# A change to a kernel

A Trainium2 kernel in raw Bass. Each change is traced through the code before it is run; then its result is given, and at the end why.

## The inputs

From the reference program:

~~~python
D_MODEL = 1024
BATCH = 1
SEQ = 256
DEPTH = 1
GRID_W = 64
CTX_LEN = 256
N_HEADS = 4
D_KEY = D_MODEL // 2
D_VAL = D_MODEL
HEAD_K = D_KEY // N_HEADS
HEAD_V = D_VAL // N_HEADS
DECAY_RANK = 16
DECAY_TAU = 16.0
CHUNK = 64
D_CONV = D_MODEL
CONV_W = 3
D_FF = ((-(-8 * D_MODEL // 3)) + 255) // 256 * 256
EPS = 1e-6
IN_SPLITS = (D_KEY, D_KEY, D_VAL, D_VAL, 2 * DECAY_RANK, D_CONV, D_CONV, D_CONV, D_MODEL, D_MODEL)
N_IN = sum(IN_SPLITS)
Q_BLOCK = 128
D_FF_2 = 2816
FFN_RES_WEIGHT = 0.5
ADA_SUBLAYERS = 3
ADA_WIDTH = ADA_SUBLAYERS * 3 * D_MODEL
MLA_HEADS = 8
MLA_Q_RANK = 256
MLA_KV_RANK = 128
MLA_NOPE = 64
MLA_ROPE = 32
MLA_V = 64
ROPE_THETA = 10000.0
CA_HEADS = 8
CA_HEAD_DIM = 64
CA_LEFT_CHUNKS = 8
CA_BAND = CA_LEFT_CHUNKS + 1
MAX_REL_DIST = 256
CA_WIDTH = CA_HEADS * CA_HEAD_DIM
MLA_OUT_WIDTH = MLA_HEADS * MLA_V
W_IN_COLS = MLA_Q_RANK + MLA_KV_RANK + MLA_ROPE + 3 * CA_WIDTH + 2 * D_MODEL
NEG_INF = -1e30
_drawn_inputs = setup_inputs
def setup_inputs(seed=0):
    out = dict(first_inputs(seed))
    for name, value in second_inputs(seed + 1).items():
        if name != "x":
            out[name + "_2"] = value
    return out
def setup_inputs(seed=0):
    import zlib
    import numpy as np
    out = dict(_drawn_inputs(seed))
    spreads = {}
    factors = {'ctx': 2.909,
     'c_ctx': 4.092,
     'b_ada': 4.261,
     'g_mix': 6.292,
     'w_dec_up': 3.168,
     'b_dec': 38.377,
     'g_head': 64.0,
     'g_ffn': 29.118,
     'g_final': 2.794,
     'mla_q_norm_2': 8.0,
     'mla_kv_norm_2': 3.252,
     'rel_bias_2': 4.617,
     'ffn2_norm_2': 3.999}
    for name, (base, spread) in spreads.items():
        noise = np.random.default_rng([zlib.crc32(name.encode()), seed]).standard_normal(out[name].shape)
        drawn = base * np.exp(spread * noise) if base else spread * noise
        out[name] = __import__('jax').numpy.asarray(drawn.astype(out[name].dtype))
    for name, factor in factors.items():
        out[name] = (out[name] * factor).astype(out[name].dtype)
    return out
~~~

## The kernel

This version passes the check below. Parts that the changes do not touch are left out, as marked.

~~~python
import math
from contextlib import ExitStack
import concourse.bass as bass
from concourse import mybir
F32 = mybir.dt.float32
F32R = mybir.dt.float32r
U32 = mybir.dt.uint32
I32 = mybir.dt.int32
ALU = mybir.AluOpType
ACT = mybir.ActivationFunctionType
AX = mybir.AxisListType
P = 128
D = 1024
T = 256
TT = T // P
KD = D // P
EPS = 1e-6
# ... lines 18 to 24 left out
NOPE, ROPE, VD = 64, 32, 64
HR = ROPE // 2
QH = NOPE + ROPE
NEG = -1e30
QR, KVR = 256, 128
UC = 256
# ... lines 31 to 49 left out
    banks, held, before = [], {}, []
# ... lines 51 to 53 left out
        elif kind in DUAL:
            b = [4, 7] if n % 2 == 0 else [5, 6]
        elif kind in ("uq", "ukv"):
            b = [0, 1, 2, 3]
        elif kind in ("bra", "brb"):
# ... lines 59 to 86 left out
ADA = []
# ... lines 88 to 101 left out
NORM_UNITS = {2: (4, 8), 3: (16, 20), 4: (28, 32), 5: (40, 44)}
VEC = {"g_mix": 0, "g_ffn": 8, "ffn1_norm_2": 16, "mix_norm_2": 24, "ffn2_norm_2": 32,
# ... lines 104 to 107 left out
PARTIAL = {2: 0, 5: 2}
BROWS = 48 + 72
ADA2_STEP = [1, 3, 5, 7, 9, 11, 12, 13, 14, 15, 16, 17]
def build(nc, a, out):
    with ExitStack() as ctx:
        def sb(name, shape, dt=F32):
            return ctx.enter_context(nc.sbuf_tensor(name, shape, dt))
        def sem(name):
            return ctx.enter_context(nc.semaphore(name))
        X = sb("X", [P, TT, D])
# ... lines 118 to 129 left out
        bank = [twin[i // 2][:, i % 2, :] for i in range(8)]
        def at(kb, words):
            return arena[:, int(kb * KB):int(kb * KB) + words]
# ... lines 133 to 153 left out
        scale = cols(2, KD)
        ss = cols(16)
        rstd = cols(16)
        part8 = cols(8)
        oss = cols(8)
        orstd = cols(8)
        one = cols(1)
        mhalf = cols(4)
# ... lines 162 to 168 left out
        ctxX = at3(64, TT, D)
# ... lines 170 to 179 left out
        on = v_l
# ... lines 181 to 208 left out
        XN = at3(24, TT, D)
        HF = at3(32, KD, T)
        sum_rows = HF[:, KD - 2:KD, :].rearrange("p k t -> p (k t)")
        sF = at(40, 512)
        hF = at(42, 512)
        yF = [at(44 + 2 * n, 512) for n in range(4)]
        aF, bF = at(60, 512), at(62, 512)
        xg = at3(44, TT, D)
# ... lines 217 to 222 left out
        Pb = [at(40, 512), at(42, 512)]
# ... lines 224 to 228 left out
        Ur = at(64, 2048)
# ... lines 230 to 283 left out
        as_mm = sem("as_mm")
        as_rows = sem("as_rows")
        as_turn = sem("as_turn")
        as_done = sem("as_done")
        gr_mm = sem("gr_mm")
        gr_done = sem("gr_done")
        x_ready = sem("x_ready")
# ... lines 291 to 296 stand in the diff
        hhi_done = sem("hhi_done")
        hlo_done = sem("hlo_done")
        zd_mm = sem("zd_mm")
# ... lines 300 to 346 left out
        sqg_piece = sem("sqg_piece")
        out_act = sem("out_act")
# ... lines 349 to 377 left out
        frs_done = sem("frs_done")
# ... lines 379 to 382 left out
        stored = sem("stored")
# ... lines 384 to 404 left out
        def cview(w, c0, n=UC):
            return w.rearrange("(k p) n -> p k n", p=P)[:, :, c0:c0 + n]
        def unit_source(kind, n):
# ... lines 408 to 414 left out
            if kind in first:
                w, c0 = first[kind]
# ... lines 417 to 426 left out
        def ada_source(n):
            blk, c0 = ADA[n - n % 2]
# ... lines 429 to 431 left out
        tok = "o (t p) d -> p (o t) d"
        block = ctx.enter_context(nc.Block())
        @block.sync
        def _(sp):
            def load_unit(u, kind, n):
                src, k, w = unit_source(kind, n)
                if u >= RING:
                    sp.wait_ge(lo_ready, u - RING + 1)
                dst = raw[ring(u)][:, 0:k * w].rearrange("p (k w) -> p k w", k=k)
                sp.dma_start(dst, src).then_inc(landed[ring(u)], 16)
            def load_ada(n):
                sp.wait_ge(*ada_done(n - 1))
                sp.dma_start(ada_half, ada_source(n)).then_inc(ada_landed, 16)
            def load_ffn(f):
# ... lines 446 to 449 left out
                def load(u, i, src, k):
                    sp.wait_ge(lo_ready, lin(3, i, u - RING + 1))
                    sp.dma_start(raw[ring(u)][:].rearrange("p (k w) -> p k w", k=k), src)\
# ... lines 453 to 456 left out
                def step(i):
                    cs = slice(UC * i + UC, UC * i + 2 * UC)
                    load(u0 + 2, i, w_in[:, :, cs], KD)
# ... lines 460 to 473 left out
            for s, name in enumerate(("c", "c_ctx", "c_2")):
                src = a[name] if name == "c_ctx" else a[name].rearrange("o n -> (o n)")
                sp.dma_start(craw[:, s, :], src.rearrange("(p k) -> p k", k=KD)).then_inc(c_in, 16)
            def load_start(j):
                sp.dma_start(ada0[j], a["w_ada"][0].rearrange("(p k) n -> p k n", k=KD)[:, :, UC * j:UC * j + UC])\
                    .then_inc(start_ada[j], 16)
            def load_quarter(q):
                ks = slice(2 * q, 2 * q + 2)
                sp.dma_start(dd_w[:, ks, :], unit_source("dd", 0)[0][:, ks, :]).then_inc(start_w[q], 16)
                sp.dma_start(raw[1][:, 2 * UC * q:2 * UC * q + 2 * UC].rearrange("p (k w) -> p k w", k=2),
                             unit_source("k", 0)[0][:, ks, :]).then_inc(start_w[q], 16)
            sp.dma_start(ctxX, a["ctx"].rearrange(tok, p=P)).then_inc(x_in[0], 16)
            sp.dma_start(X[:], a["x"].rearrange(tok, p=P)).then_inc(x_in[1], 16)
            for name, r0 in VEC.items():
                v = a[name]
                n = math.prod(v.shape) // P
                src = bass.AP(tensor=v.tensor, offset=0, ap=[[P, n], [1, P]])
                sp.dma_start(vrows[r0:r0 + n, :], src).then_inc(vec_in, 16)
            for name, r0, n in (("b_ada", 0, 48), ("b_ada_2", 48, 72)):
                src = bass.AP(tensor=a[name].tensor, offset=0, ap=[[P, n], [1, P]])
                sp.dma_start(brows[r0:r0 + n, :], src).then_inc(vec_in, 16)
# ... lines 495 to 500 left out
            for u, (kind, n) in enumerate(P1):
                if u >= 2:
                    load_unit(u, kind, n)
                if (kind, n) == ("gla_out", 0):
                    sp.wait_ge(on_done, 8)
                    sp.dma_start(Xr, a["x"].rearrange(tok, p=P)).then_inc(xr_in, 16)
            load_ffn(0)
            sp.wait_ge(x_ready, 2)
            for q, name in enumerate(("g_final", "final_norm_2")):
                if q == 0:
                    sp.dma_start(finrow[q], a[name].partition_broadcast(P)).then_inc(fin_in, 16)
            rb = a["rel_bias_2"]
            sp.dma_start(Ur, bass.AP(tensor=rb.tensor, offset=129 * H2, ap=[[H2, P], [1, T * H2]])).then_inc(u_in, 16)
            sp.dma_start(posi.bitcast(I32), a["positions_2"].rearrange("o (t p) -> p (o t)", p=P),
# ... lines 515 to 518 left out
            load_ffn(2)
            sp.wait_ge(x_ready, 6)
            sp.dma_start(finrow[1], a["final_norm_2"].partition_broadcast(P)).then_inc(fin_in, 16)
            yv = out.rearrange(tok, p=P)
# ... lines 523 to 535 stand in the diff
            return 2 * n + q + 1 if q < 2 else 2 * q + n + 1
        def norm_bank(n, b):
            return {0: (1, 2, 1, 2), 1: (4, 7, 4, 7), 2: (5, 6, 7, 2), 5: (4, 6, 7, 2)}.get(n, (4, 5, 6, 2))[b]
        def column_bank(n):
            return 7 if n == 4 else 0
# ... lines 541 to 580 left out
        def _(pool):
            n_chain = [0]
            def link(ins):
                n_chain[0] += 1
                ins.then_inc(pool_chain, 1)
                pool.wait_ge(pool_chain, n_chain[0])
            def root(dst, src, width):
                link(nc.gpsimd.tensor_scalar(dst, src, 1.0 / width, EPS, ALU.mult, ALU.add))
                return nc.gpsimd.tensor_tensor(dst, dst, mhalf[:, 0:dst.shape[1]], ALU.pow)
            def gate_bias(r):
# ... lines 591 to 598 stand in the diff
                    pool.wait_ge(sq_done, c + 1)
                    root(rstd[:, c:c + 1], ss[:, c:c + 1], D).then_inc(rstd_done, 1)
            def split_norm(n):
                pool.wait_ge(part_done, 1 if n == 2 else 2)
                p0 = PARTIAL[n]
                part = ss[:, p0:p0 + TT]
                link(nc.gpsimd.tensor_scalar(part, part, EPS, None, ALU.add))
# ... lines 606 to 642 stand in the diff
                else:
                    pool.wait_ge(start_cols, 4)
                    pool.wait_ge(unit_used, 1)
                pool.dma_start(ada_half, ada_source(n)).then_inc(ada_landed_p, 16)
            nc.gpsimd.memset(ada_flat[:, 0:KD * 32], 0.0).then_inc(c_zero, 1)
            nc.gpsimd.memset(mhalf, -0.5)
# ... lines 649 to 666 left out
            norm(0)
            norm(1)
# ... lines 669 to 688 left out
            for f in range(HR):
                ins = nc.gpsimd.memset(inv[:, f:f + 1], float(10000.0 ** (-2.0 * f / ROPE)))
            ins.then_inc(inv_done, 1)
            pool.wait_ge(u_in, 16)
            for h in range(H2):
# ... lines 694 to 700 stand in the diff
                pool.wait_ge(act_evac, EV2[j][1])
                root(rs2[:, 2 * j:2 * j + 2], ss2[:, 2 * j:2 * j + 2], w).then_inc(lat_rs, 1)
            for n in range(ADA_P2, len(ADA)):
                if n > ADA_P2:
# ... lines 705 to 711 stand in the diff
            def link(ins):
                n_chain[0] += 1
                ins.then_inc(act_chain, 1)
                act.wait_ge(act_chain, n_chain[0])
            def run(o, i, f=ACT.Copy, **kw):
                return nc.scalar.activation(o, i, f, **kw)
# ... lines 718 to 724 left out
            def squares(n):
                for t in range(TT):
                    c = 2 * n + t
                    if n < 2:
                        act.wait_ge(x_in[n], 16)
                        run(wlo[1 + n][:, D * t:D * t + D], (ctxX if n == 0 else X)[:, t, :], ACT.Square,
                            accum_out=ss[:, c:c + 1]).then_inc(sq_done, 1)
                        continue
                    act.wait_ge(x_ready, (0 if n == 2 else 4) + t + 1)
                    run(XN[:, t, D - UC:D], X[:, t, D - UC:D], ACT.Square, scale=float(D) ** -0.5,
                        accum_out=ss[:, c:c + 1]).then_inc(sq_done, 1)
            def partial_squares(n):
                act.wait_ge(x_part, 3 if n == 2 else 6)
                for t in range(TT):
# ... lines 739 to 744 stand in the diff
                        j, cs = 2 * t + x, slice(512 * x, 512 * x + 512)
                        act.wait_ge(x_piece, 4 * f + j + 1)
                        run(XN[:, t, cs], X[:, t, cs], ACT.Square, scale=float(D) ** -0.5,
# ... lines 748 to 761 stand in the diff
                               bias=shift[:, 0, k:k + 1], scale=scale[:, 0, k:k + 1])
                for k in range(KD):
                    if k % 4 < 2:
# ... lines 765 to 770 left out
            def start_quarter(q):
                h, ks = start_h[1][q], slice(2 * q, 2 * q + 2)
                act.wait_ge(start_mod, q + 1)
                act.wait_ge(tr_done, start_turned(0, q))
                for m in range(2):
                    k = 2 * q + m
                    ins = run(h[:, m, :], bank[norm_bank(0, q)][:, T * m:T * m + T], ACT.Identity,
                              bias=shift[:, 1, k:k + 1], scale=scale[:, 1, k:k + 1])
# ... lines 779 to 783 left out
            def start_split(q):
                cs = slice(2 * UC * q, 2 * UC * q + 2 * UC)
                act.wait_ge(start_w[q], 32)
                ins = run(whi[1][:, cs], raw[1][:, cs])
# ... lines 788 to 794 left out
            def evac1(u):
# ... lines 796 to 799 left out
                two = slice(2 * n, 2 * n + 2)
# ... lines 801 to 803 left out
                elif kind == "k":
                    run(kT1[:, two, :], b3[0])
                    run(kTc[:, two, :], b3[1]).then_inc(act_evac, 1)
                elif kind == "v":
                    run(v_l[:, :, UC * n:UC * n + UC], b3[0])
                    run(v_c[:, :, UC * n:UC * n + UC], b3[1]).then_inc(act_evac, 1)
                elif kind == "q":
                    run(qT1[:, two, :], b3[0], scale=float(HK) ** -0.5).then_inc(act_evac, 1)
                elif kind in ("cb", "cc"):
# ... lines 813 to 815 left out
                elif kind == "conv_out":
                    run(yT[:, two, :], b3[0]).then_inc(act_evac, 1)
                elif kind == "g":
# ... lines 819 to 821 left out
                elif kind in ("ga", "gb"):
# ... lines 823 to 827 left out
                elif kind == "gla_out":
                    act.wait_ge(mg_done, n + 1)
                    run(A_hi[:, two, :], (T0, T1)[n % 2].rearrange("p (m t) -> p m t", m=2)).then_inc(mghi_done, 1)
            def conv_tap(n):
                act.wait_ge(dve_evac, EV1[P1.index(("ch", n))][1])
                for m in range(2):
                    c = VEC["w_conv"] + KD + 2 * n + m
                    ins = run(yS[:, T * m:T * m + T], uS[:, T * m:T * m + T], scale=vec[:, c:c + 1])
# ... lines 836 to 853 left out
            def decays(g):
# ... lines 855 to 858 left out
                run(E[:, :, lo] if d == 0 else E[:, :, hi], R[:, :, hi] if d == 0 else R[:, :, lo], ACT.Exp,
                    scale=1.0 / 16).then_inc(ex_done, 1)
# ... lines 861 to 863 left out
                run(Lb[g], Ml[g % 2], ACT.Exp, scale=-1.0 / 16).then_inc(eq_done, 1)
# ... lines 865 to 912 left out
            def ffn(f):
                u0, n0 = BASE_FFN[f], NF * f
                def cross_part(i, u, b, o, done):
                    act.wait_ge(unit_used, lin(3, i, u))
                    run(pair3(o), twin[b // 2][:, :, T:2 * T]).then_inc(done, 1)
# ... lines 918 to 940 left out
            def second():
                def evac2(n2):
# ... lines 943 to 966 left out
                    if kind == "ukv":
                        for t in range(TT):
                            for x in range(2):
                                src = bank[2 * t + x][:].rearrange("p (h d) -> p h d", h=4)
                                run(kf[:, t, 4 * x:4 * x + 4, 0:NOPE], src[:, :, 0:NOPE])
                                dst = vm[:, t, 4 * x * VD:(4 * x + 4) * VD].rearrange("p (h d) -> p h d", h=4)
# ... lines 973 to 981 left out
                for n2 in range(N2):
# ... lines 983 to 985 left out
                    if n2 == 3:
# ... lines 987 to 992 left out
                        run(latF[:, 2, :], bank[7][:, 0:T], scale=vec[:, c:c + 1]).then_inc(lat_f, 1)
                        act.wait_ge(lat_f, 1)
                        run(B_hi[:, 0:3, :], latF).then_inc(lat_hi, 1)
                    for half in range(2):
                        g = head_group(n2, half)
                        if g is not None:
                            act.wait_ge(qk_tr, g + 1)
                            dst = (qT2 if g < 4 else kT2)[0:QH, 2 * (g % 4):2 * (g % 4) + 2, :]
                            run(dst, bank[6 + g % 2][0:QH, :].rearrange("p (h t) -> p h t", h=2)).then_inc(qk_sb, 1)
                        slot = job_slot(n2, half)
                        if slot is not None and slot < NJ:
# ... lines 1004 to 1008 left out
                            for x, h in enumerate(heads):
                                v = Pb[j % 2][:, K * x:K * x + K]
                                ins = run(v, v, ACT.Exp, bias=mx[:, j % 2, x:x + 1], scale=-1.0,
# ... lines 1012 to 1082 left out
            modulate(4)
            second()
            squares(5)
            modulate(5)
# ... lines 1087 to 1095 stand in the diff
                return nc.tensor.matmul(o, l, r, start=start, stop=stop, **kw)
            def three(o, w, x, stat_w, first, last, **kw):
                (wh, wl), (xh, xl) = w, x
                for j, (p, q) in enumerate(((wh, xh), (wh, xl), (wl, xh))):
# ... lines 1100 to 1102 left out
            def step_product(u, o, x, half, token_major, k, start, w0=None, check=True):
# ... lines 1104 to 1106 left out
                ms = slice(P * half, P * half + P)
                if token_major:
                    w, xx = (wh[:, k, :], wl[:, k, :]), (x[0][:, k, ms], x[1][:, k, ms])
                else:
                    ws = ms if w0 is None else slice(w0, w0 + P)
# ... lines 1112 to 1130 left out
            def norm(n):
                src = norm_source(n)
                r = n - 1
                if n == 3:
                    pe.wait_ge(x_piece, 1)
                shift_and_scale(n, column_bank(n))
                if n == 4:
                    pe.wait_ge(x_piece, 6)
# ... lines 1139 to 1150 stand in the diff
                            ins = nc.tensor.transpose(bank[norm_bank(n, b)][:, c:c + P], src[:, t, P * k:P * k + P],
                                                      ident)
                        if t == TT - 1:
                            ins.then_inc(tr_done, 1)
                if n in (3, 4):
                    pe.wait_ge(x_piece, 4 * (n - 2))
                else:
                    pe.wait_ge(x_ready, 1 if n == 2 else 5)
                gate_half(r, 1)
# ... lines 1160 to 1167 left out
            def shift_and_scale(n, b):
# ... lines 1169 to 1172 left out
                ins.then_inc(as_mm, 1)
            def turn_sums(n, b):
                pe.wait_ge(as_rows, n - 1)
                for m in range(4):
                    ins = nc.tensor.transpose(bank[b][:, P * m:P * m + P], sum_rows[:, P * m:P * m + P], ident)
                ins.then_inc(as_turn, 1)
# ... lines 1179 to 1182 left out
            def decay_products(g0):
# ... lines 1184 to 1189 left out
                for g in (g0, g0 + 1):
                    d, p, order = gla_pass(g)
                    for h in range(2):
                        for i in range(4):
                            r, c = slice(32 * i, 32 * i + 32), HK * (2 * p + h)
# ... lines 1195 to 1197 left out
            def turn_keys(g, src, done):
                src = pair3(src)
                for t in range(TT):
                    for h in range(2):
                        c = P * (2 * t + h)
                        ins = nc.tensor.transpose(bank[g][:, c:c + P], src[:, h, P * t:P * t + P], ident)
                ins.then_inc(done, 1)
# ... lines 1205 to 1215 left out
            def chunk_states(*blocks):
                pe.wait_ge(kt_sb, 4)
                for p in range(2):
                    for h in range(2):
                        for d, n in blocks:
# ... lines 1221 to 1223 left out
                            rows = slice(off, off + CH)
# ... lines 1225 to 1228 left out
            def scores(g):
# ... lines 1230 to 1233 left out
                for h in range(2):
                    for c in range(NC):
                        for x in range(2):
                            js = CH * c + CH // 2 * x
                            i0, ni = (CH * c, CH) if x == d else (js, CH // 2)
                            r0, c0 = js % P, P * (2 * (c // 2) + h) + i0 % P
# ... lines 1240 to 1300 left out
            def ffn(f):
# ... lines 1302 to 1328 left out
                def down(u, i, m, first, last):
# ... lines 1330 to 1334 left out
                    for t in range(TT):
                        for x in range(2):
                            for k in range(2):
                                ts, cs = slice(P * t, P * t + P), slice(512 * x, 512 * x + 512)
# ... lines 1339 to 1360 left out
            def second():
# ... lines 1362 to 1408 left out
                for n2, (kind, n) in enumerate(P2):
# ... lines 1410 to 1414 left out
                    if kind in ("uq", "ukv"):
# ... lines 1416 to 1420 left out
                        for t in range(TT):
                            ts = slice(P * t, P * t + P)
                            for x in range(2):
                                cs = slice(x * w // 2, (x + 1) * w // 2)
# ... lines 1425 to 1429 left out
                    elif kind in ("bra", "brb"):
# ... lines 1431 to 1435 left out
                        for m in range(4):
                            if m == 2 and n == 0 and not kk:
                                wait_banks(n2, BEFORE2[n2][1:], EV2)
                            for k in range(4):
                                if m == 0 and n == 0 and k % 2 == 0:
                                    pe.wait_ge(olo_done, 2 * kk + k // 2 + 1)
                                cs = slice(P * m, P * m + P)
# ... lines 1443 to 1469 left out
            def after_half(n2, half, job, out_group):
# ... lines 1471 to 1482 left out
                if g is not None:
# ... lines 1484 to 1492 left out
                    src = qf if g < 4 else kf
# ... lines 1494 to 1521 left out
            def start_turn(n, *quarters):
                src = norm_source(n)
                for t in range(TT):
                    pe.wait_ge(xn_done, 2 * n + t + 1)
# ... lines 1526 to 1567 left out
            pe.wait_ge(vec_in, 16 * (len(VEC) + 2))
# ... lines 1569 to 1594 left out
            for u, (kind, n) in enumerate(P1):
# ... lines 1596 to 1605 left out
                for half in range(2):
# ... lines 1607 to 1613 left out
                    elif (kind, n) == ("mix_out", 3):
# ... lines 1615 to 1629 left out
            norm(2)
            ffn(0)
            norm(3)
            ffn(1)
            norm(4)
            second()
            norm(5)
            ffn(2)
        @block.vector
        def _(dve):
            n_chain = [0]
            def link(ins):
                n_chain[0] += 1
                ins.then_inc(dve_chain, 1)
                dve.wait_ge(dve_chain, n_chain[0])
            def tt(o, x, y, op):
                return nc.vector.tensor_tensor(o, x, y, op)
            def ts(o, x, s1, s2, op0, op1=ALU.bypass):
                if s2 is None:
                    return nc.vector.tensor_scalar(o, x, s1, None, op0)
                return nc.vector.tensor_scalar(o, x, s1, s2, op0, op1)
# ... lines 1651 to 1659 left out
            def split_part(u, part):
                dve.wait_ge(hi_ready, u + 1)
                cs = slice(0, 3 * UC) if part == 0 else slice(3 * UC, KD * UC)
                ins = rest(wlo[ring(u)][:, cs], raw[ring(u)][:, cs], whi[ring(u)][:, cs])
                if part:
                    ins.then_inc(lo_ready, 1)
            def adapt(n):
                m, h, g = n - n % 2, n % 2, 2 * ADA[n][0]
                dst = acc[:, UC * ada_pos(m):UC * ada_pos(m) + 2 * UC]
                dve.wait_ge(*ada_landing(n))
                for k in range(4):
                    c = c3[:, 4 * h + k, g:g + 1]
                    if h or k:
                        dve.wait_ge(ada_mac, KD * ada_order(n) + 2 * k)
                        ins = stt(dst, ada_half[:, k, :], c, dst, ALU.mult, ALU.add)
                    else:
                        ins = ts(dst, ada_half[:, k, :], c, None, ALU.mult)
                    ins.then_inc(ada_mac, 2)
            def columns(n, b, gain, bias0, src):
                dve.wait_ge(as_turn, n - 1)
                for s in src:
                    sums = bank[b][:].rearrange("p (m x g w) -> p x g m w", m=4, x=2, g=2)[:, :, :, :, 0]
                    def by4(v):
                        return v.rearrange("p (g m) -> p g m", m=4)
                    tt(by4(shift[:, s, :]), sums[:, 0], by4(bcol[:, bias0:bias0 + KD]), ALU.add)
                    link(tt(by4(scale[:, s, :]), sums[:, 1], by4(bcol[:, bias0 + KD:bias0 + 2 * KD]), ALU.add))
                    ins = stt(scale[:, s, :], scale[:, s, :], 1.0, vec[:, gain:gain + KD], ALU.add, ALU.mult)
                ins.then_inc(as_done, 1)
            def gate_row(r):
                dve.wait_ge(gr_in, 16 * (r + 1))
                dve.wait_ge(gr_mm, r + 1)
                for x in range(2):
# ... lines 1692 to 1703 stand in the diff
            def start_columns(q):
                k = slice(2 * q, 2 * q + 2)
                v = bank[3][:, T:T + P].rearrange("p (x k s) -> p x s k", x=2, k=2)[:, :, 0:2, :]
# ... lines 1707 to 1714 left out
                link(tt(scale[:, :, k], v[:, 1], bcol[:, c:c + 2].unsqueeze(1).to_broadcast(both), ALU.add))
                g = VEC["g_mix"] + 2 * q
                stt(scale[:, :, k], scale[:, :, k], 1.0, vec[:, g:g + 2].unsqueeze(1).to_broadcast(both),
                    ALU.add, ALU.mult).then_inc(start_mod, 1)
            def start_quarter(q):
                ks = slice(2 * q, 2 * q + 2)
# ... lines 1721 to 1723 left out
                for m in range(2):
                    k = 2 * q + m
                    ins = ts(start_h[0][q][:, m, :], bank[norm_bank(1, q)][:, T * m:T * m + T],
                             scale[:, 0, k:k + 1], shift[:, 0, k:k + 1], ALU.mult, ALU.add)
# ... lines 1728 to 1731 left out
            def start_split(q):
                cs = slice(2 * UC * q, 2 * UC * q + 2 * UC)
# ... lines 1734 to 1737 left out
                ins = rest(wlo[1][:, cs], raw[1][:, cs], whi[1][:, cs])
# ... lines 1739 to 1742 left out
            def affine(n, k):
                return ts(HF[:, k, :], bank[norm_bank(n, k // 2)][:, k % 2 * T:k % 2 * T + T],
                          scale[:, 0, k:k + 1], shift[:, 0, k:k + 1], ALU.mult, ALU.add)
# ... lines 1746 to 1766 left out
            def conv(n):
                def tap(j, m):
                    c = VEC["w_conv"] + KD * j + 2 * n + m
# ... lines 1770 to 1828 left out
            def residual(u, n, b, count, old):
                T = (T0, T1)[n % 2].rearrange("p (t d) -> p t d", t=TT)
                cs = slice(UC * n, UC * n + UC)
# ... lines 1832 to 1839 left out
                tt(X[:, :, cs], old[:, :, cs], T, ALU.add).then_inc(x_part, 1)
            def last_residual(u, b, old):
                n = 3
                T3 = T1.rearrange("p (t d) -> p t d", t=TT)
                cs = slice(UC * n, UC * n + UC)
                dve.wait_ge(x_part, 2 if old is Xr else 5)
                for t in range(TT):
# ... lines 1847 to 1856 left out
                    tt(X[:, t, cs], old[:, t, cs], T3[:, t, :], ALU.add).then_inc(x_ready, 1)
# ... lines 1858 to 1931 left out
            def mask_scores(g):
                d, p = divmod(g, 2)
                both = scT[p].rearrange("p a b c -> p (a b c)")
                part = both if d == 0 else Lb[p]
# ... lines 1936 to 1979 left out
            def ffn(f):
# ... lines 1981 to 2021 left out
                for t in range(TT):
                    for x in range(2):
                        j, cs = 2 * t + x, slice(512 * x, 512 * x + 512)
# ... lines 2025 to 2028 left out
                        link(stt(yF[j], bank[j][:], 0.5 if f else 1.0, GR[:, cs], ALU.mult, ALU.mult))
                        tt(X[:, t, cs], X[:, t, cs], yF[j], ALU.add).then_inc(x_piece, 1)
                        if f == 0:
                            dve.wait_ge(x_piece, 4 * f + j + 1)
                            tt(yF[j], X[:, t, cs], finrow[0][:, cs], ALU.mult).then_inc(xg_piece, 1)
            def scaled_rows():
                dve.wait_ge(xg_piece, 4)
                for t in range(TT):
                    dve.wait_ge(frs_done, t + 1)
                    ts(X[:, t, :], xg[:, t, :], rstd[:, 12 + t:13 + t], None, ALU.mult).then_inc(x_ready, 1)
            def output_rows():
                dve.wait_ge(x_piece, 12)
# ... lines 2041 to 2047 stand in the diff
            def angles():
                dve.wait_ge(pos_in, 16)
                dve.wait_ge(inv_done, 1)
                link(nc.vector.tensor_copy(posf, posi.bitcast(I32)))
                for t in range(TT):
                    ins = ts(ang[:, HR * t:HR * t + HR], inv, posf[:, t:t + 1], None, ALU.mult)
                link(ins)
                magic = 12582912.0
                link(ts(nrd, ang, 1.0 / (2 * math.pi), magic, ALU.mult, ALU.add))
                link(ts(nrd, nrd, magic, None, ALU.subtract))
                for part in TURN:
                    link(stt(ang, nrd, -part, ang, ALU.mult, ALU.add))
                link(ts(ang, ang, 3.1415925, -3.1415925, ALU.min, ALU.max))
                link(stt(nrd, ang, -1.0, ang, ALU.mult, ALU.max))
                ts(nrd, nrd, -1.0, math.pi / 2, ALU.mult, ALU.add).then_inc(ang_done, 1)
            def bias_col(n):
                blk, c0 = ADA[NORM_UNITS[n][0]]
                return (0 if blk == 0 else 48) + c0 // P
            def second():
                gate_row(3)
                def evac2(n2):
# ... lines 2069 to 2083 left out
                    if kind == "brb":
                        def merged_low(x):
                            k = slice(4 * n + 2 * x, 4 * n + 2 * x + 2)
# ... lines 2087 to 2089 left out
                        for x in range(2):
# ... lines 2091 to 2094 left out
                            k = slice(4 * n + 2 * x, 4 * n + 2 * x + 2)
# ... lines 2096 to 2108 left out
                    if kind == "out2" and n < 3:
                        residual(u, n, b[0], EV2[n2][1], X)
                    elif kind == "out2":
                        last_residual(u, b[0], X)
# ... lines 2113 to 2131 left out
                def job(j):
# ... lines 2133 to 2139 left out
                    if kind == "mla":
                        ins = ts(s3, b3, -(float(QH) ** -0.5), None, ALU.mult)
                    else:
                        bias = U[:, heads[0]:heads[-1] + 1:2, T - K:T]
                        ins = stt(s3, b3, -(float(VD) ** -0.5), bias, ALU.mult, ALU.subtract)
# ... lines 2145 to 2148 left out
                    nc.vector.tensor_reduce(mx[:, j % 2, 0:nh], s3, AX.X, ALU.min).then_inc(jx_done, 1)
# ... lines 2150 to 2159 left out
                def merge_low(kk, m):
                    k = slice(4 * kk + 2 * m, 4 * kk + 2 * m + 2)
# ... lines 2162 to 2164 left out
                for n2 in range(N2):
# ... lines 2166 to 2174 left out
                    if n2 == 2:
                        for j, (v, w) in enumerate(((qlS, QR), (klS, KVR))):
                            dve.wait_ge(lat_rs, j + 1)
                            dve.wait_ge(act_evac, EV2[j][1])
                            for t in range(TT):
                                ins = ts(v[:, t, 0:w], v[:, t, 0:w], rs2[:, 2 * j + t:2 * j + t + 1], None, ALU.mult)
# ... lines 2181 to 2197 left out
                            heads_out(1, osb2)
                    if n2 in ADA2_STEP:
                        adapt(ADA_P2 + ADA2_STEP.index(n2))
# ... lines 2201 to 2208 stand in the diff
            start_quarter(1)
            start_split(1)
            start_quarter(2)
# ... lines 2212 to 2215 left out
            for u in range(N1):
# ... lines 2217 to 2232 left out
                    n = MOD_STEP[u]
                    adapt(n)
                if P1[u] == ("mix_out", 0):
# ... lines 2236 to 2260 stand in the diff
def turn_parts():
    left, parts = 2 * math.pi, []
    for _ in range(4):
# ... lines 2264 to 2270 left out
INS = ["x", "c", "ctx", "c_ctx", "w_ada", "b_ada", "g_mix", "w_in", "w_dec_up", "b_dec", "g_head", "w_gla_out",
       "w_conv", "w_conv_out", "w_mix_out", "g_ffn", "w_ffn_in", "w_ffn_out", "g_final", "c_2", "positions_2",
       "w_ada_2", "b_ada_2", "ffn1_norm_2", "ffn1_w_in_2", "ffn1_w_out_2", "mix_norm_2", "w_in_2", "mla_q_norm_2",
       "mla_w_uq_2", "mla_kv_norm_2", "mla_w_ukv_2", "rel_bias_2", "w_branch_a_2", "w_branch_b_2", "w_out_2",
       "ffn2_norm_2", "ffn2_w_in_2", "ffn2_w_out_2", "final_norm_2"]
def kernel(**inputs):
# ... lines 2277 to 2281 left out
    for name in INS:
        v = np.ascontiguousarray(inputs[name])
        arrays[f"in_{name}"] = v
        args[name] = nc.dram_tensor(f"in_{name}", v.shape, mybir.dt.from_np(v.dtype), kind="ExternalInput").ap()
    out = nc.dram_tensor("out_0", (1, T, D), F32, kind="ExternalOutput").ap()
# ... lines 2287 to 2289 left out
~~~

## The check

Each version is built for the chip and then run in the instruction-level simulator with its race detector on. The run must end, and the outputs must be finite and agree with the reference within bounds. A version can fail by a data race, a semaphore race, a deadlock, NaN or inf, wrong values, a read of memory that it has not written, or a refusal by the build. The simulator fills memory that was never written with NaN and refuses most reads of bytes that still belong to an earlier tile. The race detector takes semaphore waits and drains, with what follows from them, as order. Queue order serves between TensorE's matmuls and transposes, except in the row-tile case below; on another engine it does not order a compute instruction's write after an earlier compute instruction's read, whatever the distance. It also counts as data races, when nothing orders them, two engines on one PSUM bank and 32-partition quadrant, reads included; two matmuls from different row tiles of one tiling mode into one bank and quadrant; and two Pool instructions in which different Q7 cores both read or both write the same 16 partitions, the cores being counted from each operand's start partition. A wait on an engine's compute instruction covers its earlier compute instructions. Most reads of SBUF or PSUM bytes last written under another tensor's name are refused, padding included.

## Change 1, to the kernel above

~~~diff
--- before.py
+++ after.py
@@ -291,6 +291,8 @@
         sq_done = sem("sq_done")
         rstd_done = sem("rstd_done")
         xn_done = sem("xn_done")
+        xn_act = sem("xn_act")
+        root_done = sem("root_done")
         tr_done = sem("tr_done")
         h_done = sem("h_done")
         h_dve = sem("h_dve")
@@ -523,13 +525,18 @@
             for t in range(TT):
                 sp.wait_ge(out_done, t + 1)
                 sp.dma_start(yv[:, t, 0:512], XN[:, t, 0:512]).then_inc(stored, 16)
-                sp.wait_ge(out_act, t + 1)
-                sp.dma_start(yv[:, t, 512:D], XN[:, t, 512:D]).then_inc(stored, 16)
+                if t == 0:
+                    sp.wait_ge(out_act, 1)
+                    sp.dma_start(yv[:, t, 512:D], XN[:, t, 512:D]).then_inc(stored, 16)
             sp.wait_ge(stored, 64)
         def hidden_part(v, m):
             return v[:, 2 * (m % 3):2 * (m % 3) + 2, :].rearrange("p a b -> p (a b)")
         def norm_source(n):
             return ctxX if n == 0 else X[:] if n == 1 else XN
+        def scaled_count(n, t, half):
+            return 3 * n - 2 + 2 * t + half + 1
+        def root_count(n, t):
+            return {2: 1, 3: 3, 4: 5, 5: 7, 7: 9}[n] + t
         def norm_dest(n):
             return (B_hi, B_lo) if n == 0 else (A_hi, A_lo)
         def start_turned(n, q):
@@ -591,8 +598,9 @@
                 blk, c0 = ADA[GATE_UNITS[r]]
                 b = a["b_ada"] if blk == 0 else a["b_ada_2"]
                 pool.dma_start(GR, b[0, c0:c0 + D].partition_broadcast(P)).then_inc(gr_in, 16)
-            def negative_root(dst, src):
-                return nc.gpsimd.tensor_tensor(dst, src, mhalf[:, 0:dst.shape[1]], ALU.pow)
+            def sum_root(n, t, x, y):
+                c = 2 * n + t
+                return nc.gpsimd.tensor_scalar(rstd[:, c:c + 1], x, y, -0.5, ALU.add, ALU.pow)
             def norm(n):
                 for t in range(TT):
                     c = 2 * n + t
@@ -606,37 +614,31 @@
                 for t in range(TT):
                     c = 2 * n + t
                     pool.wait_ge(sq_done, (4 if n == 2 else 6) + t + 1)
-                    part = ss[:, p0 + t:p0 + t + 1]
-                    link(nc.gpsimd.tensor_tensor(part, part, ss[:, c:c + 1], ALU.add))
-                    negative_root(rstd[:, c:c + 1], part).then_inc(rstd_done, 1)
-            def piece_norm(f, c0, done):
+                    sum_root(n, t, ss[:, c:c + 1], ss[:, p0 + t:p0 + t + 1]).then_inc(root_done, 1)
+            def piece_norm(f, n):
                 for t in range(TT):
                     p = [part8[:, 2 * t + x:2 * t + x + 1] for x in range(2)]
                     pool.wait_ge(sq_piece, 4 * f + 2 * t + 1)
                     link(nc.gpsimd.tensor_scalar(p[0], p[0], EPS, None, ALU.add))
                     pool.wait_ge(sq_piece, 4 * f + 2 * t + 2)
-                    link(nc.gpsimd.tensor_tensor(p[0], p[0], p[1], ALU.add))
-                    negative_root(rstd[:, c0 + t:c0 + t + 1], p[0]).then_inc(done, 1)
+                    sum_root(n, t, p[1], p[0]).then_inc(root_done, 1)
             def twice_norm():
                 for t in range(TT):
                     p = [part8[:, 2 * t + x:2 * t + x + 1] for x in range(2)]
                     g = [part8[:, 4 + 2 * t + x:4 + 2 * t + x + 1] for x in range(2)]
                     q = rstd[:, 12 + t:13 + t]
                     pool.wait_ge(sq_piece, 2 * t + 1)
-                    link(nc.gpsimd.tensor_scalar(p[0], p[0], EPS, None, ALU.add))
-                    link(nc.gpsimd.tensor_scalar(q, p[0], EPS, None, ALU.mult))
+                    link(nc.gpsimd.tensor_scalar(q, p[0], EPS, EPS, ALU.add, ALU.mult))
                     pool.wait_ge(sqg_piece, 2 * t + 1)
                     link(nc.gpsimd.tensor_tensor(g[0], g[0], q, ALU.add))
                     pool.wait_ge(sq_piece, 2 * t + 2)
-                    link(nc.gpsimd.tensor_scalar(q, p[1], EPS, None, ALU.mult))
-                    link(nc.gpsimd.tensor_tensor(g[0], g[0], q, ALU.add))
+                    link(nc.gpsimd.tensor_scalar(g[0], p[1], EPS, g[0], ALU.mult, ALU.add))
                     pool.wait_ge(sqg_piece, 2 * t + 2)
-                    link(nc.gpsimd.tensor_tensor(g[1], g[1], g[0], ALU.add))
-                    negative_root(rstd[:, 6 + t:7 + t], g[1]).then_inc(rstd_done, 1)
+                    sum_root(3, t, g[1], g[0]).then_inc(root_done, 1)
                 for t in range(TT):
                     p = [part8[:, 2 * t + x:2 * t + x + 1] for x in range(2)]
-                    link(nc.gpsimd.tensor_tensor(p[0], p[0], p[1], ALU.add))
-                    negative_root(rstd[:, 12 + t:13 + t], part8[:, 2 * t:2 * t + 1]).then_inc(frs_done, 1)
+                    link(nc.gpsimd.tensor_scalar(p[0], p[0], EPS, None, ALU.add))
+                    sum_root(6, t, p[1], p[0]).then_inc(frs_done, 1)
             def load_ada(n):
                 if n:
                     pool.wait_ge(*ada_done(n - 1))
@@ -694,7 +696,7 @@
                 pool.wait_ge(lo_ready, BASE_FFN[1] + 6 + 3 * h)
                 link(nc.gpsimd.tensor_copy(U[:, h, :], Ur.rearrange("p (k h) -> p h k", h=H2)[:, h, ::-1]))
             nc.gpsimd.memset(U[0:CH, :, T - CH:T], NEG).then_inc(u_turned, 1)
-            piece_norm(1, 8, rstd_done)
+            piece_norm(1, 4)
             gate_bias(3)
             load_ada(ADA_P2)
             for j, w in ((0, QR), (1, KVR)):
@@ -705,7 +707,7 @@
                     load_ada(n)
             split_norm(5)
             gate_bias(4)
-            piece_norm(2, 14, frs_done)
+            piece_norm(2, 7)
         @block.scalar
         def _(act):
             n_chain = [0]
@@ -739,6 +741,9 @@
                     ins = run(XN[:, t, 0:D - UC], X[:, t, 0:D - UC], ACT.Square, scale=float(D) ** -0.5,
                               accum_out=ss[:, PARTIAL[n] + t:PARTIAL[n] + t + 1])
                 ins.then_inc(part_done, 1)
+            def copy_sums(n):
+                act.wait_ge(as_mm, n - 1)
+                run(sum_rows, bank[column_bank(n)][:]).then_inc(as_rows, 1)
             def piece_squares(f):
                 for t in range(TT):
                     for x in range(2):
@@ -748,14 +753,17 @@
                             accum_out=part8[:, j:j + 1]).then_inc(sq_piece, 1)
                         if f == 0:
                             act.wait_ge(xg_piece, j + 1)
-                            run(at(32 + 2 * j, 512), xg[:, t, cs], ACT.Square, scale=float(D) ** -0.5,
+                            run(at(32 + 2 * (j % 3), 512), xg[:, t, cs], ACT.Square, scale=float(D) ** -0.5,
                                 accum_out=part8[:, 4 + j:5 + j]).then_inc(sqg_piece, 1)
+                        if f < 2 and j == 2:
+                            copy_sums(f + 3)
             def modulate(n):
                 h, (hi, lo) = HF, norm_dest(n)
-                act.wait_ge(as_mm, n - 1)
-                if n == 3:
-                    act.wait_ge(sqg_piece, 4)
-                run(sum_rows, bank[column_bank(n)][:]).then_inc(as_rows, 1)
+                if n in (2, 5):
+                    copy_sums(n)
+                act.wait_ge(root_done, root_count(n, 1))
+                c = 2 * n + 1
+                run(XN[:, 1, 512:D], (xg if n == 3 else X)[:, 1, 512:D], scale=rstd[:, c:c + 1]).then_inc(xn_act, 1)
                 act.wait_ge(as_done, n - 1)
                 def affine(k, o):
                     return run(o[:, k, :], bank[norm_bank(n, k // 2)][:, k % 2 * T:k % 2 * T + T], ACT.Identity,
@@ -1087,9 +1095,11 @@
             ffn(2)
             piece_squares(2)
             for t in range(TT):
-                act.wait_ge(frs_done, 2 + t + 1)
+                act.wait_ge(root_done, root_count(7, t))
                 act.wait_ge(xg_piece, 4 + t + 1)
                 run(XN[:, t, 512:D], xg[:, t, 512:D], scale=rstd[:, 14 + t:15 + t]).then_inc(out_act, 1)
+            act.wait_ge(out_act, TT)
+            act.dma_start(out.rearrange(tok, p=P)[:, 1, 512:D], XN[:, 1, 512:D]).then_inc(stored, 16)
         @block.tensor
         def _(pe):
             def mm(o, l, r, start, stop, **kw):
@@ -1139,12 +1149,16 @@
                 gate_half(r, 0)
                 if n == 3:
                     keep_warm(6, 8)
+                if n in (3, 4):
+                    turn_sums(n, column_bank(n))
                 for t in range(TT):
-                    if t:
-                        turn_sums(n, column_bank(n))
                     for b in range(4):
-                        if b == 0:
-                            pe.wait_ge(xn_done, 2 * n + t + 1)
+                        if n in (2, 5) and (t, b) == (0, 2):
+                            turn_sums(n, column_bank(n))
+                        if t and b == 2:
+                            pe.wait_ge(xn_act, n - 1)
+                        elif b % 2 == 0:
+                            pe.wait_ge(xn_done, scaled_count(n, t, b // 2))
                         for kk in range(2):
                             k = 2 * b + kk
                             c = T * kk + P * t
@@ -1692,12 +1706,26 @@
                     g = GR[:, 512 * x:512 * x + 512]
                     ins = tt(g, g, bank[gate_bank(r, x)][:], ALU.add)
                 ins.then_inc(gr_done, 1)
-            def norm(n):
-                src, dst = (ctxX if n == 0 else xg if n == 3 else X), norm_source(n)
+            def start_norm(n):
+                src, dst = (ctxX if n == 0 else X), norm_source(n)
                 for t in range(TT):
                     c = 2 * n + t
                     dve.wait_ge(rstd_done, c + 1)
                     ts(dst[:, t, :], src[:, t, :], rstd[:, c:c + 1], None, ALU.mult).then_inc(xn_done, 1)
+            def norm(n, gain):
+                src = xg if n == 3 else X
+                def scaled(t, half):
+                    c, cs = 2 * n + t, slice(512 * half, 512 * half + 512)
+                    ts(XN[:, t, cs], src[:, t, cs], rstd[:, c:c + 1], None, ALU.mult).then_inc(xn_done, 1)
+                dve.wait_ge(root_done, root_count(n, 0))
+                scaled(0, 0)
+                scaled(0, 1)
+                if n in (3, 4):
+                    columns(n, column_bank(n), VEC[gain], bias_col(n), (0,))
+                dve.wait_ge(root_done, root_count(n, 1))
+                scaled(1, 0)
+                if n in (2, 5):
+                    columns(n, column_bank(n), VEC[gain], bias_col(n), (0,))
             def start_copy(q):
                 dve.wait_ge(start_mm, q + 1)
                 nc.vector.tensor_copy(start_rows[q], bank[3][:, 0:P]).then_inc(start_row, 1)
@@ -2041,7 +2069,7 @@
                 for t in range(TT):
                     tt(xg[:, t, 512:D], X[:, t, 512:D], finrow[1][:, 512:D], ALU.mult).then_inc(xg_piece, 1)
                 for t in range(TT):
-                    dve.wait_ge(frs_done, 2 + t + 1)
+                    dve.wait_ge(root_done, root_count(7, t))
                     dve.wait_ge(sq_piece, 8 + 2 * t + 1)
                     stt(XN[:, t, 0:512], X[:, t, 0:512], rstd[:, 14 + t:15 + t], finrow[1][:, 0:512], ALU.mult,
                         ALU.mult).then_inc(out_done, 1)
@@ -2201,8 +2229,8 @@
                     if P2[n2] == ("out2", 0):
                         dve.wait_ge(gr_done, 4)
                 evac2(N2 - 1)
-            norm(0)
-            norm(1)
+            start_norm(0)
+            start_norm(1)
             start_copy(0)
             start_quarter(0)
             start_split(0)
@@ -2236,25 +2264,21 @@
                     gate_row(0)
                     dve.wait_ge(gr_done, 1)
             evac1(N1 - 1)
-            norm(2)
-            columns(2, column_bank(2), VEC["g_ffn"], bias_col(2), (0,))
+            norm(2, "g_ffn")
             norm_low(2)
             ffn(0)
-            norm(3)
-            columns(3, column_bank(3), VEC["ffn1_norm_2"], bias_col(3), (0,))
+            norm(3, "ffn1_norm_2")
             split_part(BASE_FFN[1] + 1, 0)
             norm_low(3)
             split_part(BASE_FFN[1] + 1, 1)
             scaled_rows()
             ffn(1)
-            norm(4)
-            columns(4, column_bank(4), VEC["mix_norm_2"], bias_col(4), (0,))
+            norm(4, "mix_norm_2")
             split_part(BASE_P2 + 1, 0)
             norm_low(4)
             split_part(BASE_P2 + 1, 1)
             second()
-            norm(5)
-            columns(5, column_bank(5), VEC["ffn2_norm_2"], bias_col(5), (0,))
+            norm(5, "ffn2_norm_2")
             norm_low(5)
             ffn(2)
             output_rows()
~~~

### Trace

1. The hunks, in order.
 - Semaphores `xn_act` and `root_done` are added.
 - The sync engine stores three of the four output pieces; ScalarE stores the last, also on `stored`.
 - `scaled_count` and `root_count` give the new wait values.
 - Pool: `sum_root` fuses add and pow into `rstd`; `split_norm`, `piece_norm` and `twice_norm` use it and signal `root_done`; call arguments change.
 - ScalarE: `copy_sums` moves into `piece_squares` for n=3,4. Square scratch becomes `at(32 + 2 * (j % 3), 512)`, the `sqg_piece` wait goes, and ScalarE scales `XN[:, 1, 512:D]`. Output waits change.
 - TensorE: `turn_sums` moves, and waits are per half row.
 - VectorE: `start_norm` is split off, `norm` scales three half rows and calls `columns` inside. Calls change.

2. Do the `root_done` counts agree? Pool runs `split_norm(2)` (1,2), `twice_norm` (3,4), `piece_norm(1, 4)` (5,6), `split_norm(5)` (7,8), `piece_norm(2, 7)` (9,10). `root_count` gives bases 1, 3, 5, 7, 9. They agree. `rstd` columns `2 * n + t` are 4,5; 6,7; 8,9; 10,11; 14,15, and n=6 gives 12,13, all inside 16. `frs_done` is now 1,2 only, and `scaled_rows` waits `t + 1`. `rstd_done` stops at 4, which is `start_norm(1)`'s last wait.

3. Do `xn_done` counts agree? `start_norm` gives 4. Each later norm gives 3: n=2 gives 5,6,7; n=3 gives 8,9,10; n=5 gives 14,15,16. `scaled_count(2,0,0)` = 6-2+0+0+1 = 5; (2,0,1) = 6; (2,1,0) = 7; (5,1,0) = 16. For t=1, b=2 TensorE waits `xn_act` at `n - 1`, which is ScalarE's count. Banks b=0,1 take columns 0 to 511 and b=2,3 take 512 to 1023, so the halves match.

4. Pool arithmetic. Old `twice_norm`: g0 + EPS·(p0+EPS) + EPS·p1 + g1. New: `q` = (p0+EPS)·EPS, g0+q, then `p[1], EPS, g[0], ALU.mult, ALU.add`, then g1+g0. Same sum. `p[0]` is no longer raised in the first loop, but the second loop adds EPS before `sum_root(6, t, ...)`. Every intermediate is linked. The temporary `q` in `rstd` 12,13 has its reader linked before it is overwritten. Values hold.

5. Operand legality: `tensor_scalar(rstd..., x, y, -0.5, ALU.add, ALU.pow)` mixes a [P,1] fp32 pointer and an immediate in SBUF on Pool. The Trainium skill describes scalar operands of both kinds for VectorE and does not state Pool's rule for pow here. The old code already uses pow on Pool through `tensor_tensor` and two-op `tensor_scalar`. No printed line refuses the form; it remains a small risk.

6. Deadlock for n=3? ScalarE at j=2 waits `as_mm` 2. TensorE reaches `shift_and_scale(3, 0)` after ffn(0) and `x_piece` 1, neither needing that ScalarE copy. TensorE then waits `as_rows` 2 before its transposes, and VectorE's `columns` waits `as_turn` 2 after only `scaled(0, *)`. VectorE never has to supply the second row first, and `root_done` 3 needs only j=0,1 squares. No cycle. n=4: `x_piece` 6 comes from VectorE, likewise free.

7. For n=2: TensorE waits 5, does b=0,1, then `turn_sums` waits `as_rows` 1, issued by ScalarE first in `modulate(2)`. VectorE does three half rows, then `columns`. ScalarE's right half needs `root_done` 2 only. No cycle; n=5 is the same.

8. Does the earlier copy to `sum_rows` collide? HF is 8 KiB at 32 KiB, so `sum_rows` is 38 to 40. The old scratch for j=3 was 38 to 40; the new set is 32, 34, 36, then 32. So j=3 does not touch rows that TensorE is turning, and the removed `sqg_piece` wait has no remaining overlap to guard. Bank 0 for n=3 was released before `x_piece` 1, because the read of `bank[0]` is linked before that increment. Bank 7 for n=4 is written by an unchanged instruction, and ScalarE reads after `as_mm`.

9. Scratch reuse at 32: j=0 and j=3 are both ScalarE writes, with no read of the scratch. Is there order? Waits `x_piece` 4 and `xg_piece` 4 do not show j=0's completion. Order rests on the queue: the Trainium skill's PSUM page calls ScalarE's queue strict FIFO, though issue is not completion. Between the two lie five other activations (squares j=1, 2, their sqg, the copy, and square j=3). The check's stated exclusion concerns a write after an earlier read, which this is not. A strict detector could still report write after write; the old wait before an adjacent copy shows such care. This stays open as a possible race.

10. Correction to step 9: the activations between are squares j=1, sqg j=1, square j=2, sqg j=2, the copy, and square j=3, so six. The conclusion is unchanged.

11. ScalarE writing `XN[:, 1, 512:D]` over its own square scratch: Pool waited `sq_done`/`part_done` or the last `sq_piece` before `root_done` for t=1, and ScalarE waits `root_count(n, 1)`. Ordered. VectorE's half rows are covered likewise: for row 0 of n=3, `root_done` 3 follows `sq_piece` 2 and `sqg_piece` 2. ScalarE's later HF writes also follow `root_done` 4, after sqg j=3.

12. Sources. For n=3 `xg[:, 1, 512:D]` is VectorE's `yF[3]`, 50 to 52, and ScalarE has already waited `xg_piece` 4. For n=4 it waited `x_piece` 8; for n=2 and 5 the last `x_ready`. Later overwrites of X come after TensorE products that depend on `xn_act`. `part8` reuse: `x_piece` 5 follows VectorE's wait on `frs_done` 2, and f=2 squares follow ScalarE's wait on `root_done` 6.

13. `columns` now runs earlier for n=3,4, rewriting `scale`/`shift`. Their previous readers fed the preceding block's matmuls, and `root_done` for n follows results of those. VectorE reads the column bank only after `as_turn`.

14. Output: `stored` receives 16 from three sync DMAs and one ScalarE DMA; the only wait is 64, the full total, so no partial count can satisfy it. ScalarE waits `out_act` 2 before its own store. The simple store on the ScalarE queue is HWDGE, legal by the Trainium skill's DMA page.

15. Weighing: counts, values, cycles and buffers close. The riskiest new access is the j=3 scratch write at 32 KiB, held only by ScalarE's in-order queue; it is the leading failure candidate as a data race, with the Pool pow form second as a refusal. Neither is certain. The new ScalarE half row closes through `act.wait_ge(root_done, root_count(n, 1))`. The forecast is a pass.

Verdict before the run: it passes the check (chance of passing: 66 in 100).

### Result

The version was refused by the build.

~~~text
AssertionError: tensor_scalar on nc.gpsimd: op0=add and op1=pow must each be one of bypass, add, subtract, mult, max, min, is_equal, is_gt, is_ge, is_le, is_lt, the Pool engine's TENSOR_SCALAR op set (neuron-cc: NCC_IXCG966 "Instruction engine check failed (Pool)"; a bit-vector op pair is a Vector-engine-only form there, NCC_IBIR766). not_equal and the bit-vector ops run on nc.vector.tensor_scalar; divide, pow, mod and abs_max on neither engine's tensor_scalar
  line 587, in build: @block.gpsimd
  line 687, in _: split_norm(2)
  line 617, in split_norm: sum_root(n, t, ss[:, c:c + 1], ss[:, p0 + t:p0 + t + 1]).then_inc(root_done, 1)
  line 603, in sum_root: return nc.gpsimd.tensor_scalar(rstd[:, c:c + 1], x, y, -0.5, ALU.add, ALU.pow)
~~~

## Trying a fix

Steps 5 and 15 named this risk: `sum_root`, at message line 603, gives Pool's `tensor_scalar` op1=pow, outside the allowed set, first through `split_norm(2)`. One repair in the shared helper mends every caller: a linked `tensor_tensor` add into `rstd`, then `tensor_tensor` pow with `mhalf`, as `root` already does.

~~~diff
--- before.py
+++ after.py
@@ -601,5 +601,7 @@
             def sum_root(n, t, x, y):
                 c = 2 * n + t
-                return nc.gpsimd.tensor_scalar(rstd[:, c:c + 1], x, y, -0.5, ALU.add, ALU.pow)
+                total = rstd[:, c:c + 1]
+                link(nc.gpsimd.tensor_tensor(total, x, y, ALU.add))
+                return nc.gpsimd.tensor_tensor(total, total, mhalf[:, 0:1], ALU.pow)
             def norm(n):
                 for t in range(TT):
~~~

Both new operations have forms that the passing kernel used on Pool. The add is linked before the power reads it, and `root_done` or `frs_done` still follows the power alone, so the counts stand. Columns 12 and 13 are free by then, since the reader of `q` is linked. The hidden risks are the reuse of the scratch at 32 by j=3 and the mixed scalars in `twice_norm`. A pass is more likely than not. Chance of passing: 77 in 100.

The patched version failed with a data race.

~~~text
RaceCondition: Single-core race (core 0)
WRITE(arena) without proper synchronization with prior op WRITE(arena) which is Activation instruction #317, but this WRITE is only synchronized with Activation instructions through #314.
Prior Instruction I-1353 : ACT Activation wait:S[xg_piece]>=1 out=[dt.float32@arena_set+8192:[[22272, 128], [1, 512]], dt.float32@arena_set+22180:[[22272, 128], [1, 1]]] in=[dt.float32@arena_set+11264:[[22272, 128], [1, 512]], 0, 0.03125, 0] func=ActivationFunctionType.Square  update:S[sqg_piece]++1
Current Instruction I-1367 : ACT Activation wait:S[xg_piece]>=4 out=[dt.float32@arena_set+8192:[[22272, 128], [1, 512]], dt.float32@arena_set+22183:[[22272, 128], [1, 1]]] in=[dt.float32@arena_set+12800:[[22272, 128], [1, 512]], 0, 0.03125, 0] func=ActivationFunctionType.Square  update:S[sqg_piece]++1
~~~

### A second try, on top of the first

The first fault is gone: the build accepts `sum_root`, and the run now shows a race which the refusal had hidden, the one step 9 left open. Offset 8192 words in `arena` is 32 KiB. I-1353 waits `xg_piece` for 1, so it is the j=0 gain square; I-1367 waits for 4, so it is j=3. The change made the scratch `at(32 + 2 * (j % 3), 512)`, and both get 32. ScalarE's waits before j=3 prove its own instructions only through #314, while the j=0 write is #317. While both write at 32 KiB, a repair needs completion of that earlier square. Returning to `at(32 + 2 * j, 512)` would put j=3 at 38, over `sum_rows`, which TensorE may be turning. So the new scratch stays, and j=3 waits on ScalarE's own `sqg_piece` count of 3.

~~~diff
--- before.py
+++ after.py
@@ -756,4 +756,6 @@
                         if f == 0:
                             act.wait_ge(xg_piece, j + 1)
+                            if j == 3:
+                                act.wait_ge(sqg_piece, 3)
                             run(at(32 + 2 * (j % 3), 512), xg[:, t, cs], ACT.Square, scale=float(D) ** -0.5,
                                 accum_out=part8[:, 4 + j:5 + j]).then_inc(sqg_piece, 1)
~~~

The three counted increments come from j=0, 1 and 2, all issued earlier on ScalarE, so the wait cannot deadlock, and the fourth increment is ordered after it. Completion of j=0 then precedes the second write at 32 KiB. Only ffn(0)'s pass reaches the line, so the count never recurs. The risk is a further hidden race later, in the moved `columns`, the early copy for n=4 or the ScalarE store. Chance of passing: 78 in 100.

The patched version passed the check.

The pass confirms both hunks together. The add and the pow need two Pool instructions again, so `sum_root` gives up its fusion. The wait cures the scratch fault with more order than needed: only j=0 writes the same bytes, so `act.wait_ge(sqg_piece, 1)` would cover the pair, while 3 also waits for j=1 and j=2. The `% 3` scratch and the early copy remain. The patched version was not run on a chip.

## Why change 1 failed

The rule that decides the refusal comes from the message: both operations of a Pool `tensor_scalar` must belong to its fixed set, whichever operands they take. Before the change the power went through `tensor_tensor` with `mhalf`, after a separate linked instruction.

The second fault has its own rule: on an engine other than TensorE, ScalarE here, two writes to the same bytes need a wait or a drain that proves the first complete, and queue order does not serve. Before the change each gain square had its own 2 KiB of scratch, and `modulate(3)` waited for `sqg_piece` 4 before its copy overwrote the last piece.

On a chip. The build refuses this version, so no program exists and nothing reaches a chip.

The trace in hindsight. Step 5 went wrong. It saw that the old pow went through `tensor_tensor`, then took "two-op `tensor_scalar`" as support for the pow form. The other printed two-op forms on Pool use only `ALU.mult` and `ALU.add`, while every pow printed there before the change, in `root` and `negative_root`, is a `tensor_tensor` with the `mhalf` tile. That tile of -0.5, filled by `nc.gpsimd.memset(mhalf, -0.5)`, would be needless if an immediate exponent were accepted; it was the printed hint. Step 15 ranked the refusal second and still forecast a pass. Its words that the buffers close were also wrong, since the pair at 32 KiB had no wait between its writes that proves the first complete.

Step 9 found the pair at 32 KiB, j=0 and j=3, but left it open, though the check's text takes waits and drains as order and names queue order as serving between TensorE instructions. Step 8 found no overlap left for the `sqg_piece` wait to guard, and did not carry that question to the new pair. The run after the first try showed this second fault, and the patched version orders the pair with `act.wait_ge(sqg_piece, 3)`.

To carry over. When a change fuses two Pool instructions into one `tensor_scalar`, check each of its two operations against the set that Pool's `tensor_scalar` accepts: pow is outside it, and outside VectorE's `tensor_scalar` too by the message, though the passing kernel runs pow on Pool through `tensor_tensor` with a tile of exponents. When a change makes ScalarE, or another engine than TensorE, reuse a scratch buffer, look for a wait or a drain that proves the earlier write complete, even if nothing reads the scratch.
